# A change to a kernel

A Trainium2 kernel in Tile. Each change is traced through the code before it is run; then its result is given, and at the end why.

## The inputs

From the reference program:

~~~python
D_MODEL = 1024
BATCH = 1
SEQ = 1024
DEPTH = 2
GRID_W = 64
CTX_LEN = 256
N_HEADS = 8
N_KV_HEADS = 2
HEAD_DIM = D_MODEL // N_HEADS
Q_PER_KV = N_HEADS // N_KV_HEADS
ROPE_THETA = 10000.0
Q_BLOCK = 128
CONV_WIDTH = D_MODEL // 2
CONV_TAPS = 3
SGU_WIDTH = D_MODEL // 2
SGU_GROUPS = 8
SGU_GROUP_DIM = SGU_WIDTH // SGU_GROUPS
CHUNK = 128
MIX_IN = 3 * CONV_WIDTH + 2 * SGU_WIDTH
MIX_OUT = CONV_WIDTH + SGU_WIDTH
FFN_HIDDEN = -(-8 * D_MODEL // (3 * 256)) * 256
ALPHA = (2.0 * DEPTH) ** 0.25
BETA = (8.0 * DEPTH) ** -0.25
N_EVEN = (DEPTH + 1) // 2
N_ODD = DEPTH // 2
LN_EPS = 1e-5
RMS_EPS = 1e-6
kernel_name = "hybrid_conv_sgu_gqa_prefix_deepnorm"
_drawn_inputs = setup_inputs
def setup_inputs(seed: int = 0) -> dict:
    key = jax.random.key(seed)
    ks = jax.random.split(key, 21)
    f32 = jnp.float32
    nrm = lambda k, shape, s: jax.random.normal(k, shape, f32) * s
    D = D_MODEL
    return {
        "x": nrm(ks[0], (BATCH, SEQ, D), 1.0),
        "c": nrm(ks[1], (BATCH, D), 1.0),
        "ctx": nrm(ks[2], (BATCH, CTX_LEN, D), 1.0),
        "c_ctx": nrm(ks[3], (D,), 1.0),
        "ada_w": nrm(ks[4], (DEPTH, D, 6 * D), 0.5 * D ** -0.5),
        "ada_b": nrm(ks[5], (DEPTH, 6 * D), 0.01),
        "ln_g": 1.0 + nrm(ks[6], (DEPTH, 2, D), 0.05),
        "ln_b": nrm(ks[7], (DEPTH, 2, D), 0.01),
        "ffn_w_in": nrm(ks[8], (DEPTH, D, 2 * FFN_HIDDEN), D ** -0.5),
        "ffn_w_out": nrm(ks[9], (DEPTH, FFN_HIDDEN, D), BETA * FFN_HIDDEN ** -0.5),
        "mix_w_in": nrm(ks[10], (N_EVEN, D, MIX_IN), D ** -0.5),
        "conv_w": nrm(ks[11], (N_EVEN, CONV_TAPS, CONV_WIDTH), CONV_TAPS ** -0.5),
        "sgu_ln_g": 1.0 + nrm(ks[12], (N_EVEN, SGU_WIDTH), 0.05),
        "sgu_ln_b": nrm(ks[13], (N_EVEN, SGU_WIDTH), 0.01),
        "sgu_w": nrm(ks[14], (N_EVEN, SGU_GROUPS, CHUNK, CHUNK), CHUNK ** -0.5),
        "sgu_b": 1.0 + nrm(ks[15], (N_EVEN, SGU_GROUPS, CHUNK), 0.01),
        "mix_w_out": nrm(ks[16], (N_EVEN, MIX_OUT, D), BETA * MIX_OUT ** -0.5),
        "attn_w_qkv": nrm(ks[17], (N_ODD, D, (N_HEADS + 2 * N_KV_HEADS) * HEAD_DIM), D ** -0.5),
        "q_norm_g": 1.0 + nrm(ks[18], (N_ODD, HEAD_DIM), 0.05),
        "k_norm_g": 1.0 + nrm(ks[19], (N_ODD, HEAD_DIM), 0.05),
        "attn_w_out": nrm(ks[20], (N_ODD, N_HEADS * HEAD_DIM, D), BETA * (N_HEADS * HEAD_DIM) ** -0.5),
    }
def setup_inputs(seed=0):
    import zlib
    import numpy as np
    out = dict(_drawn_inputs(seed))
    spreads = {}
    factors = {'ctx': 8.0,
     'c_ctx': 8.0,
     'ada_b': 8.0,
     'ln_b': 2.796,
     'sgu_ln_g': 8.0,
     'sgu_ln_b': 8.0,
     'sgu_b': 8.0,
     'q_norm_g': 8.0,
     'k_norm_g': 8.0}
    for name, (base, spread) in spreads.items():
        noise = np.random.default_rng([zlib.crc32(name.encode()), seed]).standard_normal(out[name].shape)
        drawn = base * np.exp(spread * noise) if base else spread * noise
        out[name] = __import__('jax').numpy.asarray(drawn.astype(out[name].dtype))
    for name, factor in factors.items():
        out[name] = (out[name] * factor).astype(out[name].dtype)
    return out
~~~

## The kernel

This version passes the check below. Parts that the changes do not touch are left out, as marked.

~~~python
from contextlib import ExitStack
import concourse.bass as bass
import concourse.tile as tile
from concourse import mybir
from concourse.masks import make_identity
from concourse._compat import with_exitstack
F32 = mybir.dt.float32
F32R = mybir.dt.float32r
AF = mybir.ActivationFunctionType
ALU = mybir.AluOpType
AX = mybir.AxisListType
P = 128
D = 1024
KD = 8
SEQ = 1024
CTX = 256
HID = 2816
NJ = 22
ALPHA = 4.0 ** 0.25
LN_EPS = 1e-5
RMS_EPS = 1e-6
SCALE = 128.0 ** -0.5
@with_exitstack
# ... lines 24 to 30 stand in the diff
    up = ctx.enter_context(tc.tile_pool(name="up", bufs=NU))
    dp = ctx.enter_context(tc.tile_pool(name="dp", bufs=1, space=bass.MemoryType.DRAM))
    bpA = tc.tile_pool(name="bpA", bufs=3)
    bp = bpA.__enter__()
    wpA = tc.tile_pool(name="wpA", bufs=4)
    wp = wpA.__enter__()
    def U(shape, dt):
        return up.tile(shape, dt, tag="u", name="u")
    def T():
        return tp.tile([P, 512], F32, tag="tt", name="tt", bufs=3)
    def M2(shape):
        return tp.tile(shape, F32, tag="m2", name="m2", bufs=5)
    def after(inst, deps):
        for d in deps:
            tc.add_manual_dep(
                inst.ins, d.ins.name,
                mybir.DependencyInfo(mybir.DependencyClass.NoSync, mybir.DependencyReason.DATA),
                reason="phase order")
    ident = const.tile([P, P], F32, name="ident")
# ... lines 50 to 66 stand in the diff
        hi = wp.tile([P, 1024], F32R, tag="hi", name="hi", bufs=4)
        nc.scalar.copy(hi, wf)
        lo = wp.tile([P, 1024], F32R, tag="lo", name="lo", bufs=4)
        (lo_eng or nc.vector).tensor_tensor(out=lo, in0=wf, in1=hi.bitcast(F32), op=ALU.subtract)
        return hi, lo
    def mm3(ps, s, m, first, last):
        nc.tensor.matmul(ps, s[0], m[0], start=first, stop=False)
        nc.tensor.matmul(ps, s[0], m[1], start=False, stop=False)
        return nc.tensor.matmul(ps, s[1], m[0], start=False, stop=last)
    def bg_ada():
        todo = [(0, 2, (0, 1)), (0, 3, (0, 1)), (0, 4, (0, 1)), (0, 5, (0, 1)),
                (1, 0, (0, 1)), (1, 1, (0, 1)), (1, 2, (0,)), (1, 3, (0,)), (1, 4, (0,)), (1, 5, (0,))]
        for l, ch, vecs in todo:
# ... lines 80 to 92 stand in the diff
                                out=ac[:, v, :], in0=aw[:, a, :], scalar=sc[:, kp * 2 + a, v:v + 1],
                                in1=ac[:, v, :], op0=ALU.mult, op1=ALU.add)
                    yield
                rd = bp.tile([P, 2, 512], F32, tag="big", name="rd")
                for v in vecs:
# ... lines 98 to 106 stand in the diff
        while (l, ch) not in done:
            next(bg)
    def step(n=1):
        for _ in range(n):
            next(bg)
    def cols(v, l, ch):
        need(l, ch)
        t = const.tile([P, KD], F32, name=f"col{v}{l}{ch}")
        nc.sync.dma_start(out=t, in_=mrow[v, l, ch].rearrange("(k p) -> p k", p=P))
        return t
    def mod_cols(v, l, sub, ln):
        sh, s1 = cols(v, l, 3 * sub), cols(v, l, 3 * sub + 1)
        g, b = lnc[:, ln[0], ln[1], 0, :], lnc[:, ln[0], ln[1], 1, :]
        s = const.tile([P, KD], F32, name=f"ms{v}{l}{sub}")
        o = const.tile([P, KD], F32, name=f"mo{v}{l}{sub}")
        nc.vector.tensor_scalar(out=s1, in0=s1, scalar1=1.0, scalar2=None, op0=ALU.add)
        nc.vector.tensor_tensor(out=s, in0=s1, in1=g, op=ALU.mult)
        nc.vector.tensor_tensor(out=o, in0=s1, in1=b, op=ALU.mult)
        nc.vector.tensor_tensor(out=o, in0=o, in1=sh, op=ALU.add)
        return s, o
    def gate_bc(v, l, ch):
        need(l, ch)
        t = tp.tile([P, D], F32, tag="gate", name="gate", bufs=1)
        nc.sync.dma_start(out=t, in_=mrow[v:v + 1, l, ch, :].partition_broadcast(P))
        return t
    def split_mod(src, s, o, hi, lo, f_act=False):
        n = hi.shape[-1]
        nc.scalar.activation(hi, src, AF.Identity, bias=o, scale=s)
        f = T()
        if f_act:
            nc.scalar.activation(f[:, :n], src, AF.Identity, bias=o, scale=s)
        else:
            nc.vector.tensor_scalar(out=f[:, :n], in0=src, scalar1=s, scalar2=o, op0=ALU.mult, op1=ALU.add)
        return nc.vector.tensor_tensor(out=lo, in0=f[:, :n], in1=hi.bitcast(F32), op=ALU.subtract)
# ... lines 141 to 147 stand in the diff
        mv = small.tile([P, 2], F32, tag="mv", name="mv")
        nc.vector.bn_aggr(out=mv, in_=st)
# ... lines 150 to 173 stand in the diff
        for k in range(KD):
            ps = pp.tile([P, 512], F32, tag="tr", name="tr", bufs=2)
            for i, a in enumerate(acc):
                nc.tensor.transpose(ps[:, i * P:(i + 1) * P], a[k // 4][:, (k % 4) * P:(k % 4 + 1) * P], ident)
            if n == 512:
                hi, lo = U([P, 512], F32R), U([P, 512], F32R)
# ... lines 180 to 189 stand in the diff
            nt = acts[g][0][0].shape[-1] // P
            for i in range(nt):
                t = g * 4 + i
                if xres is not None:
                    acc[t] = [U([P, 512], F32), U([P, 512], F32)]
                for h in range(2):
                    ps = pp.tile([P, 512], F32, tag="mm", name="mm", bufs=6)
                    for k in range(K):
                        a = acts[g][k]
                        mm3(ps, (a[0][:, i * P:(i + 1) * P], a[1][:, i * P:(i + 1) * P]),
                            (ws[k][0][:, h * 512:(h + 1) * 512], ws[k][1][:, h * 512:(h + 1) * 512]),
                            k == 0, k == K - 1)
                    if xres is not None:
                        xr = M2([P, 512])
                        nc.sync.dma_start(out=xr, in_=xres[t * P:(t + 1) * P, h * 512:(h + 1) * 512])
                        nc.vector.scalar_tensor_tensor(out=acc[t][h], in0=xr, scalar=xscale, in1=ps,
                                                       op0=ALU.mult, op1=ALU.add)
                    else:
                        nc.vector.tensor_tensor(out=acc[t][h], in0=acc[t][h], in1=ps, op=ALU.add)
    def in_tile(pp, w, hT, g):
        ps = pp.tile([P, 512], F32, tag="mm", name="mm", bufs=6)
        n = hT[g][0][0].shape[-1]
        for k in range(KD):
            sl = slice(k * P, (k + 1) * P)
            mm3(ps[:, :n], (w[0][:, sl], w[1][:, sl]), hT[g][k], k == 0, k == KD - 1)
        return ps[:, :n]
    def act_pair(n):
        if n == 512:
# ... lines 218 to 232 stand in the diff
            pvs = {t: pp.tile([P, 512], F32, tag="mm", name="mm", bufs=6) for t in range(4)}
            for k in range(KD):
                ks = slice((k % 2) * 512, (k % 2) * 512 + 512)
                hk, w = hT[0][k], wv[k // 2]
                for t in range(4):
                    mm3(pvs[t], (hk[0][:, t * P:t * P + P], hk[1][:, t * P:t * P + P]), (w[0][:, ks], w[1][:, ks]),
                        k == 0, k == KD - 1)
        for t in range(nt):
            ps = pvs.get(t)
            if ps is None:
                ps = pp.tile([P, 512], F32, tag="mm", name="mm", bufs=6)
                g, c = divmod(t * P, n)
                for k in range(KD):
                    a, w = hT[g][k], wv[k // 2]
                    ks = slice((k % 2) * 512, (k % 2) * 512 + 512)
                    mm3(ps, (a[0][:, c:c + P], a[1][:, c:c + P]), (w[0][:, ks], w[1][:, ks]), k == 0, k == KD - 1)
            y = U([P, 512], F32)
            nc.scalar.activation(y, ps, AF.Gelu)
            st = small.tile([P, 6], F32, tag="st1", name="st1")
            nc.vector.bn_stats(out=st, in_=y)
            mv = small.tile([P, 2], F32, tag="mv", name="mv")
            nc.vector.bn_aggr(out=mv, in_=st)
# ... lines 255 to 266 stand in the diff
        def sgu(m):
            w = prep(A["w_m"][12 + m])
            wb = M2([P, 3, P])
            nc.sync.dma_start(out=wb[:, 0:2, :], in_=A["sgu_wT"][:, 2 * m:2 * m + 2, :])
# ... lines 271 to 276 stand in the diff
                nc.scalar.activation(gu[:, :n], ps, AF.Gelu)
                pg = pp.tile([P, 512], F32, tag="tr", name="tr", bufs=2)
                for c in range(npg):
                    for q in range(2):
                        nc.tensor.matmul(pg[q * 64:(q + 1) * 64, c * P:(c + 1) * P],
# ... lines 282 to 290 stand in the diff
                acts[g].append((hi, lo))
        def conv(m):
            wc = prep(A["w_m"][4 + m])
            wh = prep(A["w_m"][8 + m])
            wb = prep(A["w_m"][m])
            z = bp.tile([P, SEQ + 2], F32, tag="big", name="z")
            nc.vector.memset(z[:, 0:1], 0.0)
            nc.vector.memset(z[:, T_ + 1:T_ + 2], 0.0)
            for g in groups:
                pc = in_tile(pp, wc, hT, g)
                gc = T()
                nc.scalar.copy(gc[:, :n], pc)
                ph = in_tile(pp, wh, hT, g)
                nc.vector.tensor_tensor(out=z[:, 1 + g * n:1 + g * n + n], in0=ph, in1=gc[:, :n], op=ALU.mult)
            for g in groups:
                pb = in_tile(pp, wb, hT, g)
                t = T()
                tn = t[:, :n]
                nc.vector.tensor_scalar(out=tn, in0=z[:, 1 + g * n:1 + g * n + n], scalar1=cw[:, m, 1:2],
                                        scalar2=None, op0=ALU.mult)
                nc.vector.scalar_tensor_tensor(out=tn, in0=z[:, g * n:g * n + n], scalar=cw[:, m, 0:1], in1=tn,
                                               op0=ALU.mult, op1=ALU.add)
                nc.vector.scalar_tensor_tensor(out=tn, in0=z[:, 2 + g * n:2 + g * n + n], scalar=cw[:, m, 2:3], in1=tn,
                                               op0=ALU.mult, op1=ALU.add)
                nc.vector.tensor_tensor(out=tn, in0=pb, in1=tn, op=ALU.mult)
                hi, lo = act_pair(n)
                ins = split(tn, hi, lo)
                acts[g].append((hi, lo))
            return ins
        gate = [None]
        def flush(ks, first):
            nonlocal acts
            if gate[0] is None:
                gate[0] = gate_bc(v, 0, 2)
# ... lines 325 to 341 stand in the diff
        def block_in(b):
            acts = {g: [] for g in groups}
            wg = [(prep(A["ffn_in"][l, j]), prep(A["ffn_in"][l, NJ + j])) for j in range(b * nb, b * nb + nb)]
            for g in groups:
                for w in wg:
                    pg = in_tile(pp, w[0], hT, g)
                    sg = T()
                    nc.scalar.activation(sg[:, :n], pg, AF.Silu)
# ... lines 350 to 374 stand in the diff
    for k in range(KD):
# ... lines 376 to 386 stand in the diff
        nc.vector.tensor_copy(out=rw[0:2, :], in_=prow[0:2, 0:2 * P])
        for ch in range(2):
            nc.tensor.transpose(pcol[:, ch * 2:ch * 2 + 2], rw[0:2, ch * P:(ch + 1) * P], ident[0:2, 0:2])
            nc.vector.tensor_scalar(out=m0s[:, ch, k, :], in0=pcol[:, ch * 2:ch * 2 + 2], scalar1=bcol[:, ch, k:k + 1],
                                    scalar2=float(ch), op0=ALU.add, op1=ALU.add)
# ... lines 392 to 431 stand in the diff
    for t in range(2):
# ... lines 433 to 464 stand in the diff
        ln_norm(accc[t])
    hc = [ln_mod(pp, [accc[0], accc[1]], so)]
    gqk = M2([P, 4, P])
    nc.sync.dma_start(out=gqk.rearrange("p a b -> p (a b)"), in_=A["gqk"].partition_broadcast(P))
    def tables(w, g):
        C, S = U([P, 4, P], F32), U([P, 4, P], F32)
        nc.sync.dma_start(out=C, in_=A["cosT"][:, 4 * g:4 * g + 4, :])
        nc.sync.dma_start(out=S, in_=A["sinT"][:, 4 * g:4 * g + 4, :])
        nc.gpsimd.tensor_tensor(out=C, in0=C, in1=gqk[:, 2 * w:2 * w + 1, :].to_broadcast([P, 4, P]), op=ALU.mult)
        nc.gpsimd.tensor_tensor(out=S, in0=S, in1=gqk[:, 2 * w + 1:2 * w + 2, :].to_broadcast([P, 4, P]), op=ALU.mult)
        return C, S
    def rms_rope(ps, nh, tab, i, g_only=None):
        n = nh * P
        sq = T()
        nc.scalar.activation(sq[:, :n], ps, AF.Square)
        ms = small.tile([P, 4], F32, tag="ms", name="ms")
        nc.vector.tensor_reduce(out=ms[:, :nh], in_=sq[:, :n].rearrange("p (h d) -> p h d", d=P), axis=AX.X, op=ALU.add)
        nc.vector.tensor_scalar(out=ms[:, :nh], in0=ms[:, :nh], scalar1=1.0 / P, scalar2=RMS_EPS, op0=ALU.mult, op1=ALU.add)
        rs = small.tile([P, 4], F32, tag="rs4", name="rs4")
        nc.gpsimd.tensor_tensor(out=rs[:, :nh], in0=ms[:, :nh], in1=mhalf[:, :nh], op=ALU.pow)
# ... lines 485 to 502 left out
    def tok_mm(hTg, c, w):
        ps = pp.tile([P, 512], F32, tag="mm", name="mm", bufs=6)
        for k in range(KD):
            a, ww = hTg[k], w[k // 2]
            ks = slice((k % 2) * 512, (k % 2) * 512 + 512)
# ... lines 508 to 512 left out
    for half in range(2):
        wq = [prep(A["wq"][half, i]) for i in range(4)]
        for t in range(8):
            g, i = divmod(t, 4)
            ps = tok_mm(hT[g], i * P, wq)
            q = rms_rope(ps, 4, qtab[g], i)
            tr = pp.tile([P, 512], F32, tag="tr", name="tr", bufs=2)
            for h in range(4):
                nc.tensor.transpose(tr[:, h * P:(h + 1) * P], q[:, h * P:(h + 1) * P], ident)
            hi, lo = U([P, 512], F32R), U([P, 512], F32R)
# ... lines 523 to 530 left out
    def kv_tile(hTg, c, tab, i):
        ps = tok_mm(hTg, c, wkv)
# ... lines 533 to 537 left out
    ktr = [pp.tile([P, 512], F32, tag="tr", name="tr", bufs=2) for _ in range(2)]
# ... lines 539 to 547 left out
    for g in range(2):
        ktab = tables(1, g)
        ktr = [pp.tile([P, 512], F32, tag="tr", name="tr", bufs=2) for _ in range(2)]
# ... lines 551 to 555 left out
        for kv in range(2):
            hi, lo = U([P, 512], F32R), U([P, 512], F32R)
# ... lines 558 to 573 left out
    def load_q(n):
        t, kv, p = units[n]
        if t >= 4 and p == 0:
            qT[t, kv] = (U([P, 512], F32R), U([P, 512], F32R))
            for x in range(2):
                i1 = nc.sync.dma_start(out=qT[t, kv][x].bitcast(F32), in_=q_d[t, kv, x])
# ... lines 580 to 585 left out
        sb = pa.tile([P, 512], F32, tag="tr", name="tr", bufs=4)
# ... lines 587 to 590 left out
    def score_b(n, h):
# ... lines 592 to 597 left out
        nm = small.tile([P, 1], F32, tag="nm", name="nm", bufs=4)
# ... lines 599 to 608 left out
        norm.append(nc.gpsimd.tensor_scalar(out=pt, in0=pt, scalar1=rc, scalar2=1.0, op0=ALU.mult, op1=ALU.mult))
    def trans(n, k2):
        tr = pa.tile([P, 512], F32, tag="tr", name="tr", bufs=4)
        for kk in range(2):
# ... lines 613 to 618 left out
    def pv(n, k2):
# ... lines 620 to 624 left out
        for kk in range(2):
# ... lines 626 to 630 left out
        if k2 == NB - 1:
            if p == 0:
                oT[t, kv] = (U([P, 512], F32R), U([P, 512], F32R))
            hi, lo = (x[:, p * 256:(p + 1) * 256] for x in oT[t, kv])
# ... lines 635 to 665 left out
    ppC = tc.tile_pool(name="ppC", bufs=1, space=PS, reuse_waits="tile")
    pp = ppC.__enter__()
    wpC = tc.tile_pool(name="wpC", bufs=4, reuse_waits="tile")
    wp = wpC.__enter__()
    gate = gate_bc(0, 1, 2)
    acc = {}
    for kv in range(2):
        ws = [prep(A["wo"][kv * 4 + h], gate) for h in range(4)]
        for t in range(8):
            a = [[x[:, h * P:(h + 1) * P] for x in oT[t, kv]] for h in range(4)]
            if kv == 0:
                acc[t] = [U([P, 512], F32), U([P, 512], F32)]
            for h in range(2):
                ps = pp.tile([P, 512], F32, tag="mm", name="mm", bufs=6)
                for k in range(4):
                    mm3(ps, a[k], (ws[k][0][:, h * 512:(h + 1) * 512], ws[k][1][:, h * 512:(h + 1) * 512]), k == 0, k == 3)
                if kv == 0:
                    xr = M2([P, 512])
                    nc.sync.dma_start(out=xr, in_=xr_d[t * P:(t + 1) * P, h * 512:(h + 1) * 512])
                    nc.vector.tensor_tensor(out=acc[t][h], in0=xr, in1=ps, op=ALU.add)
# ... lines 686 to 705 stand in the diff
def _layouts(i):
    import numpy as np
    f = lambda a: np.ascontiguousarray(a)
    a = {k: np.asarray(v) for k, v in i.items()}
    x, cx = a["x"][0], a["ctx"][0]
    r = {}
    r["x"], r["cx"] = f(x), f(cx)
    r["xT"] = f(x.T).reshape(KD, P, SEQ)
    r["cxT"] = f(cx.T).reshape(KD, P, CTX)
    r["cc"] = f(np.stack([a["c"][0].reshape(KD, P).T, a["c_ctx"].reshape(KD, P).T], axis=-1))
    r["ada_w"], r["ada_b"] = f(a["ada_w"]), f(a["ada_b"])
    r["ada_b0"] = f(a["ada_b"][0, :2 * D].reshape(2, KD, P).transpose(2, 0, 1))
    r["ln_g"], r["ln_b"] = f(a["ln_g"]), f(a["ln_b"])
    cl = lambda z: z.reshape(2, 2, KD, P).transpose(3, 0, 1, 2)
    r["lnc"] = f(np.stack([cl(a["ln_g"]), cl(a["ln_b"])], axis=3))
    mt = lambda w: f(w.reshape(KD, P, -1, P).transpose(2, 1, 0, 3)).reshape(-1, P, KD * P)
    pairs = lambda w: f(w.reshape(4, 2, P, 512).transpose(0, 2, 1, 3)).reshape(4, P, 1024)
    w = a["mix_w_in"][0]
# ... lines 724 to 730 stand in the diff
    r["ffn_in"] = f(np.stack([mt(a["ffn_w_in"][l]) for l in range(2)]))
    r["ffn_out"] = f(a["ffn_w_out"]).reshape(2, NJ, P, D)
    qkv = a["attn_w_qkv"][0]
    r["wq"] = f(np.stack([pairs(qkv[:, h * 512:(h + 1) * 512]) for h in range(2)]))
    r["wkv"] = pairs(qkv[:, 1024:])
    r["wo"] = f(a["attn_w_out"][0]).reshape(KD, P, D)
    sw = lambda g: g.reshape(2, 2, 32)[:, ::-1, :].reshape(P)
    qg, kg = a["q_norm_g"][0], a["k_norm_g"][0]
    r["gqk"] = f(np.concatenate([qg, sw(qg), kg, sw(kg)])).reshape(1, 4 * P)
    n = np.arange(SEQ)
    inv = 10000.0 ** (-np.arange(32, dtype=np.float64) / 32)
    inv = inv.astype(np.float32)
    ar = ((n // 64).astype(np.float32)[:, None] * inv).astype(np.float64)
    ac = ((n % 64).astype(np.float32)[:, None] * inv).astype(np.float64)
    cos = np.concatenate([np.cos(ar), np.cos(ar), np.cos(ac), np.cos(ac)], axis=1).astype(np.float32)
    sin = np.concatenate([-np.sin(ar), np.sin(ar), -np.sin(ac), np.sin(ac)], axis=1).astype(np.float32)
    tk = lambda z: f(z.reshape(8, P, P).transpose(1, 0, 2))
# ... lines 748 to 761 left out
~~~

## The check

Each version is built for the chip and then run in the instruction-level simulator with its race detector on. The run must end, and the outputs must be finite and agree with the reference within bounds. A version can fail by a data race, a semaphore race, a deadlock, NaN or inf, wrong values, a read of memory that it has not written, or a refusal by the build. The simulator fills memory that was never written with NaN and refuses most reads of bytes that still belong to an earlier tile. Tile gives a tile its slot at its first write; tiles of one tag take their slots in the order in which the code first writes them, while other ready work may be reordered; a deadlock over slots is found when the kernel is built.

## Change 1, to the kernel above

~~~diff
--- before.py
+++ after.py
@@ -24,7 +24,10 @@
 def hybrid_kernel(ctx: ExitStack, tc: tile.TileContext, A, out):
     nc = tc.nc
     PS = bass.MemoryType.PSUM
-    NU = 63
+    NU = 61
+    LASTK = 3
+    CF = False
+    ENG = [nc.gpsimd]
     const = ctx.enter_context(tc.tile_pool(name="const", bufs=1))
     small = ctx.enter_context(tc.tile_pool(name="small", bufs=2))
     tp = ctx.enter_context(tc.tile_pool(name="tp", bufs=3))
@@ -50,17 +53,13 @@
     make_identity(nc, ident)
     mhalf = const.tile([P, 4], F32, name="mhalf")
     nc.vector.memset(mhalf, -0.5)
-    lnc = const.tile([P, 2, 2, 2, KD], F32, name="lnc")
-    nc.sync.dma_start(out=lnc, in_=A["lnc"])
-    cw = const.tile([P, 4, 3], F32, name="cw")
-    nc.sync.dma_start(out=cw, in_=A["convw"])
     cc = const.tile([P, KD, 2], F32, name="cc")
     nc.sync.dma_start(out=cc, in_=A["cc"])
     sc = const.tile([P, KD, 2], F32, name="sc")
     nc.scalar.activation(sc, cc, AF.Silu)
     mrow = dp.tile([2, 2, 6, D], F32, name="mrow")
     def prep(src, gate=None, lo_eng=None):
-        wf = wp.tile([P, 1024], F32, tag="wf", name="wf", bufs=3)
+        wf = wp.tile([P, 1024], F32, tag="wf", name="wf", bufs=4)
         nc.sync.dma_start(out=wf, in_=src)
         if gate is not None:
             nc.vector.tensor_tensor(out=wf, in0=wf, in1=gate, op=ALU.mult)
@@ -80,13 +79,17 @@
             for hf in range(2):
                 c0 = ch * D + hf * 512
                 ac = bp.tile([P, 2, 512], F32, tag="big", name="ac")
-                nc.gpsimd.memset(ac, 0.0)
+                i1 = nc.gpsimd.memset(ac, 0.0)
+                if "start" in marks:
+                    after(i1, [marks["start"]])
                 for v in vecs:
                     nc.sync.dma_start(out=ac[0:1, v, :], in_=A["ada_b"][l:l + 1, c0:c0 + 512])
                 for kp in range(4):
                     aw = bp.tile([P, 2, 512], F32, tag="big", name="aw")
-                    nc.sync.dma_start(
+                    i1 = nc.sync.dma_start(
                         out=aw, in_=A["ada_w"][l, kp * 256:(kp + 1) * 256, c0:c0 + 512].rearrange("(a p) n -> p a n", p=P))
+                    if "start" in marks:
+                        after(i1, [marks["start"]])
                     for a in range(2):
                         for v in vecs:
                             nc.vector.scalar_tensor_tensor(
@@ -98,9 +101,11 @@
                     nc.gpsimd.partition_all_reduce(rd[:, v, :], ac[:, v, :], P, bass.bass_isa.ReduceOp.add)
                     nc.sync.dma_start(out=mrow[v:v + 1, l, ch, hf * 512:(hf + 1) * 512], in_=rd[0:1, v, :])
                 yield
+                marks.pop("start", None)
             done.add((l, ch))
         while True:
             yield
+    marks = {}
     done = set()
     bg = bg_ada()
     def need(l, ch):
@@ -141,7 +146,7 @@
     def split(src, hi, lo):
         nc.scalar.copy(hi, src)
         return nc.vector.tensor_tensor(out=lo, in0=src, in1=hi.bitcast(F32), op=ALU.subtract)
-    def ln_norm(a):
+    def ln_norm(a, act=False):
         st = small.tile([P, 2, 6], F32, tag="st", name="st")
         for h in range(2):
             nc.vector.bn_stats(out=st[:, h, :], in_=a[h])
@@ -150,24 +155,37 @@
         ve = small.tile([P, 1], F32, tag="ve", name="ve")
         nc.vector.tensor_scalar(out=ve, in0=mv[:, 1:2], scalar1=LN_EPS, scalar2=None, op0=ALU.add)
         rs = small.tile([P, 1], F32, tag="rs", name="rs")
-        nc.gpsimd.tensor_tensor(out=rs, in0=ve, in1=mhalf[:, 0:1], op=ALU.pow)
+        marks["pow"] = nc.gpsimd.tensor_tensor(out=rs, in0=ve, in1=mhalf[:, 0:1], op=ALU.pow)
+        if act:
+            nb = small.tile([P, 1], F32, tag="nb", name="nb")
+            nc.vector.tensor_scalar(out=nb, in0=mv[:, 0:1], scalar1=rs[:, 0:1], scalar2=-1.0, op0=ALU.mult, op1=ALU.mult)
         for h in range(2):
-            nc.vector.tensor_scalar(out=a[h], in0=a[h], scalar1=mv[:, 0:1], scalar2=rs[:, 0:1],
-                                    op0=ALU.subtract, op1=ALU.mult)
-    def ln_rows(l, i, scale=True):
-        r = []
-        for nm in ("ln_g", "ln_b"):
-            for h in range(2):
-                t = M2([P, 512])
-                nc.sync.dma_start(out=t, in_=A[nm][l, i:i + 1, h * 512:(h + 1) * 512].partition_broadcast(P))
-                if scale:
-                    nc.gpsimd.tensor_scalar(out=t, in0=t, scalar1=ALPHA, scalar2=1.0, op0=ALU.mult, op1=ALU.mult)
-                r.append(t)
-        return r
-    def resid(a, rows, eng):
+            if act:
+                nc.scalar.activation(a[h], a[h], AF.Identity, bias=nb, scale=rs[:, 0:1])
+            else:
+                nc.vector.tensor_scalar(out=a[h], in0=a[h], scalar1=mv[:, 0:1], scalar2=rs[:, 0:1],
+                                        op0=ALU.subtract, op1=ALU.mult)
+    def ln_row(nm, l, i, h, scale=True):
+        t = M2([P, 512])
+        nc.sync.dma_start(out=t, in_=A[nm][l, i:i + 1, h * 512:(h + 1) * 512].partition_broadcast(P))
+        if scale:
+            nc.gpsimd.tensor_scalar(out=t, in0=t, scalar1=ALPHA, scalar2=1.0, op0=ALU.mult, op1=ALU.mult)
+        return t
+    def resid(tiles, l, i, engs, then=None):
         for h in range(2):
-            eng.tensor_tensor(out=a[h], in0=a[h], in1=rows[h], op=ALU.mult)
-            eng.tensor_tensor(out=a[h], in0=a[h], in1=rows[2 + h], op=ALU.add)
+            g, b = ln_row("ln_g", l, i, h), ln_row("ln_b", l, i, h)
+            for t, a in enumerate(tiles):
+                eng = engs[t % len(engs)]
+                i1 = eng.tensor_tensor(out=a[h], in0=a[h], in1=g, op=ALU.mult)
+                eng.tensor_tensor(out=a[h], in0=a[h], in1=b, op=ALU.add)
+                if eng is nc.gpsimd:
+                    after(i1, [marks["pow"]])
+                if then is not None:
+                    then(t, h)
+    deferred = []
+    def run_deferred():
+        while deferred:
+            deferred.pop(0)()
     def ln_mod(pp, acc, so):
         n = len(acc) * P
         res = []
@@ -180,10 +198,9 @@
             else:
                 t = U([P, 2, n], F32R)
                 hi, lo = t[:, 0, :], t[:, 1, :]
-            marks["mod"] = split_mod(ps[:, :n], so[0][:, k:k + 1], so[1][:, k:k + 1], hi, lo, True)
+            split_mod(ps[:, :n], so[0][:, k:k + 1], so[1][:, k:k + 1], hi, lo, True)
             res.append((hi, lo))
         return res
-    marks = {}
     def out_block(pp, acts, ws, acc, groups, xres=None, xscale=1.0):
         K = len(ws)
         for g in groups:
@@ -218,15 +235,12 @@
             return U([P, 512], F32R), U([P, 512], F32R)
         t = U([P, 2, n], F32R)
         return t[:, 0, :], t[:, 1, :]
-    def mixer(pp, hT, v, xsrc, acc):
+    def mixer(pp, hT, v, xsrc, acc, wv=None, hook=None):
         groups = list(range(len(hT)))
         n = hT[0][0][0].shape[-1]
         T_ = n * len(groups)
         nt = T_ // P
-        vr = [M2([P, 512]) for _ in range(2)]
-        nc.sync.dma_start(out=vr[0], in_=A["sgu_g"].partition_broadcast(P))
-        nc.sync.dma_start(out=vr[1], in_=A["sgu_b"].partition_broadcast(P))
-        wv = [prep(A["w_v"][i]) for i in range(4)]
+        wv = wv or [prep(A["w_v"][i]) for i in range(4)]
         vn = []
         pvs = {}
         if v == 0:
@@ -255,12 +269,11 @@
             ve = small.tile([P, 1], F32, tag="ve", name="ve")
             nc.vector.tensor_scalar(out=ve, in0=mv[:, 1:2], scalar1=LN_EPS, scalar2=None, op0=ALU.add)
             rs = small.tile([P, 1], F32, tag="rs", name="rs")
-            nc.gpsimd.tensor_tensor(out=rs, in0=ve, in1=mhalf[:, 0:1], op=ALU.pow)
+            marks["pow"] = nc.gpsimd.tensor_tensor(out=rs, in0=ve, in1=mhalf[:, 0:1], op=ALU.pow)
             nc.vector.tensor_scalar(out=y, in0=y, scalar1=mv[:, 0:1], scalar2=rs[:, 0:1], op0=ALU.subtract, op1=ALU.mult)
-            nc.gpsimd.tensor_tensor(out=y, in0=y, in1=vr[0], op=ALU.mult)
-            nc.gpsimd.tensor_tensor(out=y, in0=y, in1=vr[1], op=ALU.add)
             vn.append(y)
             step(3 if v == 0 and t >= 4 else 0)
+        run_deferred()
         last = None
         npg = n // P
         acts = {g: [] for g in groups}
@@ -271,6 +284,11 @@
             for q in range(2):
                 nc.sync.dma_start(out=wb[q * 64:(q + 1) * 64, 2, :],
                                   in_=A["sgu_bias"][2 * m + q:2 * m + q + 1, :].partition_broadcast(64))
+            pr = pp.tile([P, 512], F32, tag="tr", name="tr", bufs=2)
+            for q in range(2):
+                nc.tensor.matmul(pr[q * 64:(q + 1) * 64, 0:P], ones, wb[:, q, :], start=True, stop=True)
+            nc.vector.scalar_tensor_tensor(out=wb[:, 2, :], in0=pr[:, 0:P], scalar=sgb[:, 4 + m:5 + m], in1=wb[:, 2, :],
+                                           op0=ALU.mult, op1=ALU.add)
             for g in groups:
                 ps = in_tile(pp, w, hT, g)
                 gu = T()
@@ -282,9 +300,11 @@
                                          vn[g * npg + c][:, (2 * m + q) * 64:(2 * m + q + 1) * 64],
                                          wb[:, q, :], start=True, stop=True)
                 y = T()
-                nc.vector.tensor_tensor(out=y[:, :n].rearrange("p (c x) -> p c x", x=P),
-                                        in0=pg[:, :n].rearrange("p (c x) -> p c x", x=P),
-                                        in1=wb[:, 2:3, :].to_broadcast([P, npg, P]), op=ALU.add)
+                nc.vector.scalar_tensor_tensor(out=y[:, :n].rearrange("p (c x) -> p c x", x=P),
+                                               in0=pg[:, :n].rearrange("p (c x) -> p c x", x=P),
+                                               scalar=sgb[:, m:m + 1],
+                                               in1=wb[:, 2:3, :].to_broadcast([P, npg, P]),
+                                               op0=ALU.mult, op1=ALU.add)
                 nc.vector.tensor_tensor(out=y[:, :n], in0=y[:, :n], in1=gu[:, :n], op=ALU.mult)
                 hi, lo = act_pair(n)
                 split(y[:, :n], hi, lo)
@@ -325,17 +345,23 @@
             ws = [prep(A["w_mo"][k], gate[0]) for k in ks]
             out_block(pp, acts, ws, acc, groups, xsrc if first else None, ALPHA)
             acts = {g: [] for g in groups}
-        for m in range(4):
-            sgu(m)
-            step(2 if v == 0 else 0)
-        flush([4, 5, 6, 7], True)
-        for b in range(2):
-            for m in range(2):
-                last = conv(2 * b + m)
-                step(2 if v == 0 else 0)
-            flush([2 * b, 2 * b + 1], False)
+        n_st = 2 if v == 0 else 0
+        order = [(sgu, m, 4 + m) for m in range(4)] + [(conv, m, m) for m in range(4)]
+        if v == 1 and CF:
+            order = order[4:] + order[:4]
+        cuts = [4, 5, 8] if LASTK < 4 else [4, 8]
+        ks, first = [], True
+        for i, (f, m, k) in enumerate(order):
+            last = f(m)
+            step(n_st)
+            ks.append(k)
+            if i == 7 and hook is not None:
+                hook(last)
+            if i + 1 in cuts:
+                flush(ks, first)
+                ks, first = [], False
         return last
-    def ffn(pp, l, hT, v, acc, nb=2, steps=0):
+    def ffn(pp, l, hT, v, acc, nb=2, steps=0, hook=None):
         groups = list(range(len(hT)))
         n = hT[0][0][0].shape[-1]
         gate = gate_bc(v, l, 5)
@@ -350,25 +376,39 @@
                     pu = in_tile(pp, w[1], hT, g)
                     nc.vector.tensor_tensor(out=sg[:, :n], in0=pu, in1=sg[:, :n], op=ALU.mult)
                     hi, lo = act_pair(n)
-                    split(sg[:, :n], hi, lo)
+                    marks["in"] = split(sg[:, :n], hi, lo)
                     acts[g].append((hi, lo))
             return acts
-        prev = None
+        pend = {g: [] for g in groups}
+        j0 = 0
+        def out(n):
+            nonlocal pend, j0
+            ws = [prep(A["ffn_out"][l, j0 + q], gate) for q in range(n)]
+            out_block(pp, {g: pend[g][:n] for g in groups}, ws, acc, groups)
+            pend = {g: pend[g][n:] for g in groups}
+            j0 += n
         nblk = NJ // nb
         for b in range(nblk):
             cur = block_in(b)
-            if prev is not None and b < nblk - 1:
-                ws = [prep(A["ffn_out"][l, (b - 1) * nb + q], gate) for q in range(nb)]
-                out_block(pp, prev, ws, acc, groups)
-                prev = None
-            prev = cur if prev is None else {g: prev[g] + cur[g] for g in groups}
+            run_deferred()
+            if b == nblk - 1:
+                out(2 * nb - LASTK)
+            elif b > 0:
+                out(nb)
+            pend = {g: pend[g] + cur[g] for g in groups}
             step(steps)
-        ws = [prep(A["ffn_out"][l, (nblk - 2) * nb + q], gate) for q in range(2 * nb)]
-        out_block(pp, prev, ws, acc, groups)
+        if hook is not None:
+            hook()
+        out(LASTK)
     ppA = tc.tile_pool(name="ppA", bufs=1, space=PS)
     pp = ppA.__enter__()
+    lnc = const.tile([P, 2, 2, 2, KD], F32, name="lnc")
+    cw = const.tile([P, 4, 3], F32, name="cw")
+    sgb = const.tile([P, 8], F32, name="sgb")
+    ones = const.tile([P, 64], F32, name="ones")
+    nc.vector.memset(ones, 1.0)
     bcol = const.tile([P, 2, KD], F32, name="bcol")
-    nc.sync.dma_start(out=bcol, in_=A["ada_b0"])
+    wv = []
     m0s = const.tile([P, 2, KD, 2], F32, name="m0s")
     hT = [[], []]
     xf = {}
@@ -376,11 +416,13 @@
         prow = pp.tile([P, 512], F32, tag="mm", name="mm", bufs=6)
         pcol = pp.tile([P, 512], F32, tag="tr", name="tr", bufs=2)
         for ch in range(2):
-            aw = wp.tile([P, KD, P], F32, tag="wf", name="wf", bufs=3)
+            aw = wp.tile([P, KD, P], F32, tag="wf", name="wf", bufs=4)
             nc.sync.dma_start(out=aw, in_=A["ada_w"][0, :, ch * D + k * P:ch * D + (k + 1) * P].rearrange(
                 "(a p) n -> p a n", p=P))
             for a in range(KD):
                 nc.tensor.matmul(prow[0:2, ch * P:(ch + 1) * P], sc[:, a, :], aw[:, a, :], start=a == 0, stop=a == KD - 1)
+        if k == 0:
+            nc.sync.dma_start(out=bcol, in_=A["ada_b0"])
         xf[k] = U([P, 512], F32)
         nc.sync.dma_start(out=xf[k], in_=A["xT"][k, :, 0:512])
         rw = M2([P, 2 * P])
@@ -392,40 +434,46 @@
         hi, lo = U([P, 512], F32R), U([P, 512], F32R)
         split_mod(xf[k], m0s[:, 1, k, 0:1], m0s[:, 0, k, 0:1], hi, lo)
         hT[0].append((hi, lo))
+        if k % 2 == 0:
+            wv.append(prep(A["w_v"][k // 2]))
+        if k == 1:
+            nc.sync.dma_start(out=lnc, in_=A["lnc"])
+            nc.sync.dma_start(out=cw, in_=A["convw"])
+            nc.sync.dma_start(out=sgb, in_=A["sgu_gb"])
     for k in range(KD):
         xf = U([P, 512], F32)
         nc.sync.dma_start(out=xf, in_=A["xT"][k, :, 512:1024])
         hi, lo = U([P, 512], F32R), U([P, 512], F32R)
-        split_mod(xf, m0s[:, 1, k, 0:1], m0s[:, 0, k, 0:1], hi, lo)
+        marks["start"] = split_mod(xf, m0s[:, 1, k, 0:1], m0s[:, 0, k, 0:1], hi, lo)
         hT[1].append((hi, lo))
+    hc = [[]]
+    def ctx_start(last):
+        for q in range(2):
+            xf = wp.tile([P, 1024], F32, tag="wf", name="wf", bufs=4)
+            nc.sync.dma_start(out=xf.rearrange("p (k n) -> p k n", n=CTX),
+                              in_=A["cxT"][q * 4:(q + 1) * 4].rearrange("k p n -> p k n"))
+            for kk in range(4):
+                k = q * 4 + kk
+                hi, lo = act_pair(CTX)
+                src = xf[:, kk * CTX:(kk + 1) * CTX]
+                i1 = nc.scalar.activation(hi, src, AF.Identity, bias=m0s[:, 0, k, 1:2], scale=m0s[:, 1, k, 1:2])
+                f = T()
+                i2 = nc.vector.tensor_scalar(out=f[:, :CTX], in0=src, scalar1=m0s[:, 1, k, 1:2], scalar2=m0s[:, 0, k, 1:2],
+                                             op0=ALU.mult, op1=ALU.add)
+                nc.vector.tensor_tensor(out=lo, in0=f[:, :CTX], in1=hi.bitcast(F32), op=ALU.subtract)
+                after(i1, [last])
+                after(i2, [last])
+                hc[0].append((hi, lo))
     acc = {}
-    last = mixer(pp, hT, 0, A["x"], acc)
+    last = mixer(pp, hT, 0, A["x"], acc, wv, ctx_start)
     so = mod_cols(0, 0, 1, (0, 0))
-    rows = ln_rows(0, 0)
     hT = []
     for g in range(2):
         for t in range(4 * g, 4 * g + 4):
             ln_norm(acc[t])
         hT.append(ln_mod(pp, [acc[t] for t in range(4 * g, 4 * g + 4)], so))
-    for t in range(8):
-        resid(acc[t], rows, nc.gpsimd)
-    hc = [[]]
-    for q in range(2):
-        xf = wp.tile([P, 1024], F32, tag="wf", name="wf", bufs=3)
-        nc.sync.dma_start(out=xf.rearrange("p (k n) -> p k n", n=CTX),
-                          in_=A["cxT"][q * 4:(q + 1) * 4].rearrange("k p n -> p k n"))
-        for kk in range(4):
-            k = q * 4 + kk
-            hi, lo = act_pair(CTX)
-            src = xf[:, kk * CTX:(kk + 1) * CTX]
-            i1 = nc.scalar.activation(hi, src, AF.Identity, bias=m0s[:, 0, k, 1:2], scale=m0s[:, 1, k, 1:2])
-            f = T()
-            i2 = nc.vector.tensor_scalar(out=f[:, :CTX], in0=src, scalar1=m0s[:, 1, k, 1:2], scalar2=m0s[:, 0, k, 1:2],
-                                         op0=ALU.mult, op1=ALU.add)
-            nc.vector.tensor_tensor(out=lo, in0=f[:, :CTX], in1=hi.bitcast(F32), op=ALU.subtract)
-            after(i1, [last])
-            after(i2, [last])
-            hc[0].append((hi, lo))
+    accl = [acc[t] for t in range(8)]
+    deferred.append(lambda: resid(accl, 0, 0, ENG))
     accc = {}
     mixer(pp, hc, 1, A["cx"], accc)
     xn_d = dp.tile([CTX, D], F32, name="xn_d")
@@ -433,32 +481,29 @@
         ln_norm(accc[t])
         for h in range(2):
             nc.sync.dma_start(out=xn_d[t * P:(t + 1) * P, h * 512:(h + 1) * 512], in_=accc[t][h])
-    ffn(pp, 0, hT, 0, acc, steps=7)
+    hcf = []
+    def ctx_ffn_start():
+        so = mod_cols(1, 0, 1, (0, 0))
+        accc.clear()
+        for t in range(2):
+            accc[t] = [U([P, 512], F32), U([P, 512], F32)]
+            for h in range(2):
+                i1 = nc.sync.dma_start(out=accc[t][h], in_=xn_d[t * P:(t + 1) * P, h * 512:(h + 1) * 512])
+                after(i1, [marks["in"]])
+        hcf.append(ln_mod(pp, [accc[0], accc[1]], so))
+        resid([accc[0], accc[1]], 0, 0, [nc.vector])
+    ffn(pp, 0, hT, 0, acc, steps=7, hook=ctx_ffn_start)
     so = mod_cols(0, 1, 0, (0, 1))
-    rows = ln_rows(0, 1)
     xr_d = dp.tile([SEQ, D], F32, name="xr_d")
     hT = []
     for g in range(2):
         for t in range(4 * g, 4 * g + 4):
             ln_norm(acc[t])
         hT.append(ln_mod(pp, [acc[t] for t in range(4 * g, 4 * g + 4)], so))
-    last = marks["mod"]
-    for g in range(2):
-        for t in range(4 * g, 4 * g + 4):
-            resid(acc[t], rows, (nc.vector, nc.gpsimd)[t % 2])
-            for h in range(2):
-                 nc.sync.dma_start(out=xr_d[t * P:(t + 1) * P, h * 512:(h + 1) * 512], in_=acc[t][h])
-    so = mod_cols(1, 0, 1, (0, 0))
-    rows = ln_rows(0, 0)
-    accc = {}
-    for t in range(2):
-        accc[t] = [U([P, 512], F32), U([P, 512], F32)]
-        for h in range(2):
-            i1 = nc.sync.dma_start(out=accc[t][h], in_=xn_d[t * P:(t + 1) * P, h * 512:(h + 1) * 512])
-            after(i1, [last])
-    hc = [ln_mod(pp, [accc[0], accc[1]], so)]
-    for t in range(2):
-        resid(accc[t], rows, nc.vector)
+    accl2 = [acc[t] for t in range(8)]
+    deferred.append(lambda: resid(accl2, 0, 1, ENG, lambda t, h: nc.sync.dma_start(
+        out=xr_d[t * P:(t + 1) * P, h * 512:(h + 1) * 512], in_=accl2[t][h])))
+    hc = hcf
     ffn(pp, 0, hc, 1, accc)
     so = mod_cols(1, 1, 0, (0, 1))
     for t in range(2):
@@ -686,20 +731,21 @@
                 else:
                     nc.vector.tensor_tensor(out=acc[t][h], in0=acc[t][h], in1=ps, op=ALU.add)
     so = mod_cols(0, 1, 1, (1, 0))
-    rows = ln_rows(1, 0)
     hT = []
     for g in range(2):
         for t in range(4 * g, 4 * g + 4):
             ln_norm(acc[t])
         hT.append(ln_mod(pp, [acc[t] for t in range(4 * g, 4 * g + 4)], so))
+    accl3 = [acc[t] for t in range(8)]
+    deferred.append(lambda: resid(accl3, 1, 0, ENG))
+    ffn(pp, 1, hT, 0, acc)
+    rows = [ln_row(nm, 1, 1, h, scale=False) for nm in ("ln_g", "ln_b") for h in range(2)]
     for t in range(8):
-        resid(acc[t], rows, nc.gpsimd)
-    ffn(pp, 1, hT, 0, acc)
-    rows = ln_rows(1, 1, scale=False)
-    for t in range(8):
-        ln_norm(acc[t])
-        resid(acc[t], rows, nc.vector)
+        ln_norm(acc[t], act=True)
         for h in range(2):
+            nc.vector.tensor_tensor(out=acc[t][h], in0=acc[t][h], in1=rows[h], op=ALU.mult)
+            eng = nc.vector if t == 7 and h == 1 else nc.gpsimd
+            eng.tensor_tensor(out=acc[t][h], in0=acc[t][h], in1=rows[2 + h], op=ALU.add)
             nc.sync.dma_start(out=out[t * P:(t + 1) * P, h * 512:(h + 1) * 512], in_=acc[t][h])
     ppC.__exit__(None, None, None)
     wpC.__exit__(None, None, None)
@@ -724,7 +770,7 @@
     r["w_m"] = mt(w[:, :2048])
     r["w_v"] = pairs(w[:, 2048:])
     r["convw"] = f(a["conv_w"][0].reshape(3, 4, P).transpose(2, 1, 0))
-    r["sgu_g"], r["sgu_b"] = f(a["sgu_ln_g"]), f(a["sgu_ln_b"])
+    r["sgu_gb"] = f(np.concatenate([a["sgu_ln_g"][0].reshape(4, P).T, a["sgu_ln_b"][0].reshape(4, P).T], axis=1))
     r["sgu_wT"] = f(a["sgu_w"][0].transpose(2, 0, 1))
     r["sgu_bias"] = f(a["sgu_b"][0])
     r["w_mo"] = f(a["mix_w_out"][0]).reshape(KD, P, D)
~~~

### Trace

1. The diff, hunk by hunk.
 - `NU` goes from 63 to 61, and `wf` from 3 to 4 slots.
 - `lnc` and `cw` move later; `sgb` and `ones` are new.
 - `bg_ada` takes `marks["start"]` order edges.
 - `ln_norm` gains an ACT form, `ln_rows` becomes `ln_row`, and `resid` is deferred through `deferred`.
 - `mixer` drops the `vr` multiply and add, adds a `pr` matmul (tag `tr`), takes a prebuilt `wv` and a `hook`, and cuts its flushes at `[4, 5, 8]`.
 - `ffn` uses `pend`/`j0`, `LASTK` and a `hook`.
 - The startup loop preps `wv` and loads the constants. Context modulation moves into `ctx_start`, the context FFN start into `ctx_ffn_start`.
 - The final norm now runs partly on ACT and GpSimd. The layout writes `sgu_gb`.

2. SGU algebra. Formerly vn = y*g + b per channel, then a contraction over tokens. Now `pg` holds the contraction of the plain y. Its partition q*64+r of block m is channel 128m+64q+r, and column m of `reshape(4, P).T` holds exactly that channel. The b term is b times the token sum of the weight. `ones` [128,64] as stationary gives that sum on 64 rows for each q, and `scalar=sgb[:, 4 + m:5 + m]` multiplies it into `wb[:, 2, :]`. For m=3 the column is 7 of 8. The value is preserved.

3. Operands there. Each `scalar_tensor_tensor` has one PSUM input and one SBUF input, within the Trainium skill's limit of one PSUM tensor input on VectorE. The two `pr` matmuls write partitions 0-63 and 64-127, so their zero regions are different quadrants; 128 fp32 columns fit a bank. Tag `tr` has 2 slots, and `pr` is released after one read.

4. Who writes the new names? `ones` is memset before any mixer call. `sgb`, `cw` and `lnc` are loaded at k == 1, `bcol` at k == 0 ahead of its first read in `m0s`. `marks` exists before `bg` is first advanced, which is at `step(3 ...)` with t=4, after `marks["start"]` is set. How `A` receives `sgu_gb` lies in lines left out.

5. SBUF space, in bytes per partition. u: 61*2048 = 124928. tp: 3*2048 + 5*2048 + 4096 = 20480. wp: (4+4+4)*4096 = 49152. bp: 3*4128 = 12384. These total 206944. Visible constants come to roughly 2 KB and small tiles to about 1 KB, so about 209.9 KB against about 208 KiB (about 212,800). Relative to before, u loses 4096, `wf` gains 4096, and `ones`, `sgb` and `nb` add a few hundred bytes. It fits on what is printed.

6. Do 61 u slots suffice in the x mixer? hT takes 32, vn 8, four sgu acts 16: 56. vn is then dead; acc takes 8 for group 0 (56), group 0's acts free 8, acc's second 8 makes 56. conv 0 gives 32+16+4 = 52, its flush frees 4, and conv 1-3 give 32+16+12 = 60. `ctx_start` adds 8 after conv 3's last read of hT, by when 32 are releasing. This closes.

7. Context mixer: new hT 32, acc 16, hc 8, vn 2: 58. sgu acts 0-2 bring 61. sgu 3's act is written after the last `pg` matmul that reads vn, so two slots return first: 60. The flush then writes `acc[0][0]` (61), and `acc[0][1]` would be the 62nd. Does anything later release one? The four acts are freed by t=1's matmuls, which need only PSUM: four `mm` tiles for two t and two h, of 6. They do not read acc, so as ready work they run and release four. No cycle.

8. The same mixer's cut at 8: 56 + 4 accc = 60, conv 1's act is 61, conv 2's act must wait. hc frees 8 after conv 3's `pb` matmuls. conv 3 needs three weight slots (conv 2's are done), one `big` slot (z of conv 2 has been read; the paused `bg_ada` holds at most its `ac`), and `tt`: conv 2's t, then `gc`, then t, three in all. None waits for conv 2's act, so hc is released and it proceeds.

9. FFN: hT and acc 48, pend 8, cur 8 is 64. At b=1 five of cur's eight tiles get slots, so g=1, w=0's `lo` waits. The remaining `pg`/`pu` matmuls write PSUM and use two of three `tt` slots, so the weights release; `out(2)` then gets its two `hi`/`lo` and frees pend. At b=10, `out(1)` frees 4, leaving 48+4+8 = 60. Count: 9*2 + 1 + 3 = 22 = NJ, and 3 weights fit 4 slots.

10. `ctx_ffn_start` writes accc (4) and 8 context tiles after block_in(10), when hT's 32 release. Next hT: 32+16+4+8 = 60. The context FFN's block 0 wants 62 at its second act; the deferred `resid` plus the `xr_d` stores free acc, and they depend on neither act nor weight tiles. M2 needs g and b, two of 5, per half.

11. Is the deferred residual ordered against its users? The mult is in place on acc after the transposes that read it, in code order, and Tile tracks that. For x it is written in the context mixer, before any `out`. For accl3 it comes after block_in(0), before b=1's `out`. For accl2 it precedes later reads of `xr_d`. The context `resid` is in the hook, ahead of `ffn(pp, 0, hc, 1, accc)`. `marks["pow"]` points backwards each time.

12. Final norm: `nb` = -mean*rs, and Identity with `scale=rs` gives (a-mean)*rs. `rows` is g0, g1, b0, b1, matching `rows[h]` and `rows[2 + h]`; four of five M2 slots. GpSimd adds SBUF operands only, as required since it cannot touch PSUM.

13. Attention's u usage with 61 slots: hT 32, hc 8, two query tables 4, and stored q tiles up to 16 approach 60. Table 0 is last used at t=3 of the second half, which eases the transient pairs. The spill lines and attention buffers are left out, so this stays an open risk without a shown fault.

14. Weighing: values, initialisation and ordering close, and the tight places release slots through work that does not need the waiting tile. The riskiest new access is the context mixer's conv 2 act with 61 slots; it closes through conv 3's `pb = in_tile(pp, wb, hT, g)`, which ends hc. The forecast is a pass, with a slot deadlock as the chief alternative.

Verdict before the run: it passes the check (chance of passing: 77 in 100).

### Result

The version passed the check.

## Why change 1 passed

A near version deadlocked:

~~~text
DeadlockException: Deadlock detected!
Tile u_3698 (needed by I-3730, InstTensorScalarPtr from kernel.py::219) is waiting for a slot of tag 'u' (without tag= or offset=, a tile's tag is its name) of pool 'up' (bufs=61); all of that tag's slots are held by u_1327, u_1328, u_1361, u_1362, u_1395, u_1396, u_1429, u_1430, u_1463, u_1464, u_1497, u_1498, u_1531, u_1532, u_1565, u_1566, u_2523, u_2528, u_2533, u_2538, u_2545, u_2550, u_2555, u_2560, u_2842, u_2843, u_2853, u_2854, u_2864, u_2865, u_2875, u_2876, u_2886, u_2887, u_2897, u_2898, u_2908, u_2909, u_2919, u_2920, u_2974, u_2975, u_2985, u_2986, u_2996, u_2997, u_3007, u_3008, [cut]
[cut]
~~~

From that version to this one (the hunks that bear on the fault; 9 others are left out):

~~~diff
--- before.py
+++ after.py
@@ -27,5 +27,6 @@
     NU = 61
     LASTK = 3
-    ENG = [nc.vector]
+    CF = False
+    ENG = [nc.gpsimd]
     const = ctx.enter_context(tc.tile_pool(name="const", bufs=1))
     small = ctx.enter_context(tc.tile_pool(name="small", bufs=2))
@@ -343,5 +348,5 @@
         n_st = 2 if v == 0 else 0
         order = [(sgu, m, 4 + m) for m in range(4)] + [(conv, m, m) for m in range(4)]
-        if v == 1:
+        if v == 1 and CF:
             order = order[4:] + order[:4]
         cuts = [4, 5, 8] if LASTK < 4 else [4, 8]
~~~

The tightest place is `up` in the context mixer. Until the x FFN starts, x's `acc` holds 16 slots and `hT` 32, leaving 13 of 61. `hc` takes 8 and `vn` 2.

With `CF = False`, the four sgu blocks run first. Their `pg` matmuls are the last readers of `vn`, so both slots return before the first flush. `hc` 8 plus four `accc` tiles then makes 60.

The near version's `if v == 1:` put the convs first. `vn` and `hc` were then both needed by sgu blocks written after the first flush. Even with every conv act freed, 16+32+8+2+4 = 62.

The message fits. It lists 16 `acc`, 8 `hc` and 24 `hT` tiles before the cut. The line shifts that the hunk headers print on either side, 1 and 5, fit its line to the `scalar_tensor_tensor` in `out_block`, which is line 222 of this version, and the 32 ids from u_3698 to I-3730 fit the second tile of a pair. That is likely `acc[1][1]`, the 62nd; the five slots beyond the remaining `hT` tiles are cut, so this is not shown. The rule comes from the message and the code: a slot returns only after its tile's last use, and here the last reader came after the blocked write and, through the order in which the tags take their slots, waited behind it.

On a chip. No chip run of this version is shown, and a pass in the simulator leaves that open.

The trace in hindsight. The forecast was right. Step 7 decided it: sgu 3's `pg` matmuls end `vn`, "so two slots return first: 60". Recounted, 16+32+8+4 is 60, and the flush then swaps four acts for four `accc` tiles. Step 8 covers the convs that follow. The trace stated the sgu-first order but did not name `CF` as its guard.

The sums in steps 5, 6, 9 and 10 recount correctly: 206944 bytes, 56 and 60 slots, 22 weights.

Step 13, on the attention slots, and the arrival of `sgu_gb` in step 4 rested on left-out lines. The pass settles both for the check, along with the doubt about total SBUF space.

To carry over. When a change reorders blocks around a flush or trims a pool, count the slots at that flush including the tiles that later-written blocks still read, since those cannot return in time unless their readers can run as ready work that does not need the waiting tile. Here two `vn` tiles made 62 against 61.
